# A change to a kernel

A Trainium2 kernel in Tile for eight cores. Each change is traced through the code before it is run; then its result is given, and at the end why.

## The inputs

From the reference program:

~~~python
D_MODEL = 1024
BATCH = 1
SEQ = 512
DEPTH = 1
N_HEADS = 16
N_KV_HEADS = 2
GROUP = N_HEADS // N_KV_HEADS
HEAD_DIM = 64
WINDOW = 128
BLOCK = 128
ATTN_SCALE = 1.0 / math.sqrt(HEAD_DIM)
NEG_INF = -1e30
POOL_WINDOWS = (2, 4, 8, 16)
N_POOL_GROUPS = len(POOL_WINDOWS)
POOL_GROUP = 128
POOL_W = N_POOL_GROUPS * POOL_GROUP
Q_W = N_HEADS * HEAD_DIM
KV_W = N_KV_HEADS * HEAD_DIM
IN_W = Q_W + 2 * KV_W + POOL_W + 2 * D_MODEL
SPLITS = (Q_W, Q_W + KV_W, Q_W + 2 * KV_W, Q_W + 2 * KV_W + POOL_W, Q_W + 2 * KV_W + POOL_W + D_MODEL)
PEER_HEADS = 8
N_KEYS = 128
N_EXPERTS = N_KEYS * N_KEYS
D_KEY = 256
D_HALF = D_KEY // 2
PEER_TOPK = 16
PEER_CHUNK = 128
EPS = 1e-5
kernel_name = 'hybrid_swa_pool_peer_block'
_drawn_inputs = setup_float32
def setup_float32(seed: int = 0) -> dict:
    key = jax.random.key(0)
    ks = jax.random.split(key, 16)
    f32 = jnp.float32
    L = DEPTH
    nrm = lambda k, shape, std: jax.random.normal(k, shape, f32) * std
    return {
        'x': jax.random.normal(ks[0], (BATCH, SEQ, D_MODEL), f32),
        'ln_mix_g': 1.0 + nrm(ks[1], (L, D_MODEL), 0.05),
        'w_in': nrm(ks[2], (L, D_MODEL, IN_W), D_MODEL ** -0.5),
        'b_in': nrm(ks[3], (L, IN_W), 0.02),
        'attn_sinks': nrm(ks[4], (L, N_HEADS), 0.5),
        'w_attn_up': nrm(ks[5], (L, Q_W, D_MODEL), Q_W ** -0.5),
        'w_pool_grp': nrm(ks[6], (L, N_POOL_GROUPS, POOL_GROUP, POOL_GROUP), POOL_GROUP ** -0.5),
        'pool_scale': 1.0 + nrm(ks[7], (L, POOL_W), 0.1),
        'w_pool_up': nrm(ks[8], (L, POOL_W, D_MODEL), POOL_W ** -0.5),
        'w_o': nrm(ks[9], (L, D_MODEL, D_MODEL), D_MODEL ** -0.5),
        'ln_ffn_g': 1.0 + nrm(ks[10], (L, D_MODEL), 0.05),
        'w_query': nrm(ks[11], (L, D_MODEL, PEER_HEADS * D_KEY), D_MODEL ** -0.5),
        'sub_keys': nrm(ks[12], (L, PEER_HEADS, 2, N_KEYS, D_HALF), D_HALF ** -0.5),
        'u_experts': nrm(ks[13], (L, N_EXPERTS, D_MODEL), D_MODEL ** -0.5),
        'v_experts': nrm(ks[14], (L, N_EXPERTS, D_MODEL), PEER_HEADS ** -0.5),
        'ln_final_g': 1.0 + nrm(ks[15], (D_MODEL,), 0.05),
    }
def setup_float32(seed=0):
    import zlib
    import numpy as np
    out = dict(_drawn_inputs(seed))
    spreads = {}
    factors = {'b_in': 2.749, 'attn_sinks': 8.0}
    for name, (base, spread) in spreads.items():
        noise = np.random.default_rng([zlib.crc32(name.encode()), seed]).standard_normal(out[name].shape)
        drawn = base * np.exp(spread * noise) if base else spread * noise
        out[name] = __import__('jax').numpy.asarray(drawn.astype(out[name].dtype))
    for name, factor in factors.items():
        out[name] = (out[name] * factor).astype(out[name].dtype)
    return out
def setup_inputs():
    return {k: jnp.asarray(v).astype(jnp.bfloat16) for k, v in setup_float32(0).items()}
~~~

## The kernel

This version passes the check below. Parts that the changes do not touch are left out, as marked.

~~~python
import math
import concourse.bass as bass
from concourse import mybir
BF = mybir.dt.bfloat16
F32 = mybir.dt.float32
I32 = mybir.dt.int32
F32R = mybir.dt.float32r
OP = mybir.AluOpType
AF = mybir.ActivationFunctionType
AX = mybir.AxisListType
G8 = [list(range(8))]
MESH = ("core_a", "core_b", "hbm")
NEG = -1.0e30
def input_shard_spec():
    return {
        "w_query": (None, None, MESH),
        "sub_keys": (None, MESH, None, None, None),
        "u_experts": (None, MESH, None),
        "v_experts": (None, MESH, None),
    }
def kernel(tc, ins, outs):
    nc = tc.nc
    out = outs[0]
    V, A, P, T, S = nc.vector, nc.scalar, nc.gpsimd, nc.tensor, nc.sync
    x = ins["x"][0]
    w_in = ins["w_in"][0]
    b_in = ins["b_in"]
    w_up = ins["w_attn_up"][0]
    w_grp = ins["w_pool_grp"][0]
    w_pup = ins["w_pool_up"][0]
    w_o = ins["w_o"][0]
    w_q = ins["w_query"][0]
    sub_keys = ins["sub_keys"][0]
    u_e = ins["u_experts"][0]
    v_e = ins["v_experts"][0]
    NOSYNC = mybir.DependencyInfo(mybir.DependencyClass.NoSync, mybir.DependencyReason.DATA)
    SYNC = mybir.DependencyInfo(mybir.DependencyClass.Sync, mybir.DependencyReason.DATA)
    def a2a(dst, src, pattern, stream, **kw):
        with tc.collective(replica_groups=G8, shared_outs=[dst], sems=1, stream=stream) as cc:
            (recv,) = cc.sems
            inc = cc.remote_dma_broadcast_einops(dst, src, remote_sem=recv, **{kw.pop("kind", "rearrange"): pattern}, **kw)
            cc.wait_inc(recv, inc, acquire=[dst])
    def dcol(k):
        return slice(256 * (k // 2) + k % 2, 256 * (k // 2) + 256, 2)
    class Pair:
        def __init__(self, dsts, stream):
            self.cm = tc.collective(replica_groups=G8, shared_outs=list(dsts), sems=len(dsts), stream=stream)
            self.k = len(dsts)
            self.cc = self.cm.__enter__()
            self.n = 0
        def send(self, dst, src, pattern, kind="rearrange"):
            sem = self.cc.sems[self.n]
            self.n += 1
            inc = self.cc.remote_dma_broadcast_einops(dst, src, remote_sem=sem, **{kind: pattern})
            self.cc.wait_inc(sem, inc, acquire=[dst])
            if self.n == self.k:
                self.cm.__exit__(None, None, None)
    pid_s = S.partition_id()
    pid_v = V.partition_id()
    with tc.sbuf_pool(name="c", bufs=1) as C:
        hN = C.tile([64, 4, 2, 128], F32, name="hN")
        hR = C.tile([128, 2, 64, 4], F32, name="hR")
        gfin = C.tile([64, 256], F32, name="gfin")
        uT = C.tile([128, 16, 8, 128], BF, name="uT")
        skT = C.tile([128, 2, 128], BF, name="skT")
        xcut = ((0, 2), (2, 4), (4, 8))
        xall = [C.tile([128, 8, b - a, 64], BF, name=f"xall{a}") for a, b in xcut]
        F_cm = tc.sbuf_pool(name="f", bufs=1)
        F = F_cm.__enter__()
        rG = F.tile([128, 128], BF, name="rG")
        nc.vector.memset(rG[:], 0.0)
        rA = F.tile([32, 128], BF, name="rA")
        rB = F.tile([4, 384], BF, name="rB")
        A.dma_start(out=rG[0:8, :], in_=ins["ln_mix_g"][0].rearrange("(k p) -> k p", p=128))
        xt = F.tile([128, 4, 1024], BF, name="xt")
        for t in range(4):
            S.dma_start(out=xt[:, t, :], in_=x[t * 128:(t + 1) * 128, :])
        wkv = F.tile([128, 8, 128], BF, name="wkv")
        wqz = F.tile([128, 8, 128], BF, name="wqz")
        wpz = F.tile([128, 8, 64], BF, name="wpz")
        wgt = F.tile([128, 8, 256], BF, name="wgt")
        kvh = pid_s // 4
        segs = [
            (wkv[:, :, 0:64], kvh * 64 + 1024, 64),
            (wkv[:, :, 64:128], kvh * 64 + 1152, 64),
            (wqz[:], pid_s * 128, 128),
            (wpz[:], pid_s * 64 + 1280, 64),
            (wgt[:], pid_s * 256 + 1792, 256),
        ]
        w_in3 = w_in.rearrange("(k p) n -> p k n", p=128)
        brow = uT[0:1, 11].rearrange("o k t -> o (k t)")
        gf4 = F.tile([4, 256], BF, name="gf4")
        for n_, (o, src, n) in enumerate(segs):
            S.dma_start(out=o, in_=w_in3[:, :, bass.ds(src, n)])
            if n_ == 1:
                S.dma_start(out=rA[0:30, :], in_=b_in[0].rearrange("(k p) -> k p", p=128))
                S.dma_start(out=rA[30:32, :].rearrange("h (s d) -> h s d", s=2), in_=b_in[0, 1024:1280].rearrange("(s h d) -> h s d", s=2, h=2))
                S.dma_start(out=brow[0:1, 512:528], in_=ins["attn_sinks"][0:1, :])
            if n_ == 2:
                S.dma_start(out=brow[0:1, 0:256].rearrange("o (a b) -> o a b", a=4), in_=b_in[0:1, bass.ds(pid_s * 64 + 1280, 64)].unsqueeze(1).to_broadcast([1, 4, 64]))
            if n_ == 3:
                S.dma_start(out=rB[:, 256:384], in_=ins["pool_scale"][0].rearrange("(k p) -> k p", p=128))
                S.dma_start(out=rB[:, 0:256], in_=ins["ln_ffn_g"][0].rearrange("(k p) -> k p", p=256))
        wg = F.tile([64, 128], BF, name="wg")
        S.dma_start(out=wg[:], in_=w_grp.rearrange("o p n -> (o p) n")[bass.ds(pid_s * 64, 64), :])
        wau = F.tile([128, 8, 1024], BF, name="wau")
        wau3 = w_up.rearrange("(k p) n -> p k n", p=128)
        for h in range(2):
            S.dma_start(out=wau[:, 4 * h:4 * h + 4, :], in_=wau3[:, 4 * h:4 * h + 4, :])
        wpu = F.tile([128, 4, 1024], BF, name="wpu")
        S.dma_start(out=wpu[:], in_=w_pup.rearrange("(k p) n -> p k n", p=128))
        xo = F.tile([64, 1024], BF, name="xo")
        S.dma_start(out=xo[:], in_=x[bass.ds(pid_s * 64, 64), :])
        wos = [F.tile([128, 8, 256], BF, name=f"wo{h}") for h in range(4)]
        wo3 = w_o.rearrange("(k p) n -> p k n", p=128)
        held0, held1, held2 = [], [], []
        S.dma_start(out=gf4[:], in_=ins["ln_final_g"].rearrange("(q f) -> q f", f=256))
        for h in range(4):
            ld = S.dma_start(out=wos[h][:], in_=wo3[:, :, 256 * h:256 * h + 256])
            if h >= 2:
                (held0 if h == 2 else held1).append(ld)
        u3 = u_e.rearrange("(i p) d -> p i d", p=128)
        uns = []
        def u_load(b):
            un = C.tile([128, 2, 1024], BF, name="uv", bufs=8)
            uns.append(un)
            return S.dma_start(out=un[:], in_=u3[:, 2 * b:2 * b + 2, :])
        sk = F.tile([128, 2, 128], BF, name="sk")
        held1.append(u_load(0))
        wq = C.tile([128, 8, 256], BF, name="wq")
        held1.append(u_load(1))
        held1.append(S.dma_start(out=wq[:].rearrange("p (k a) n -> p k (a n)", a=2), in_=w_q.rearrange("(k p a) n -> p k (a n)", p=128, a=2)))
        held1.append(S.dma_start(out=sk[:], in_=sub_keys[0].rearrange("s k d -> k s d")))
        EN = mybir.EngineType
        with tc.psum_pool(name="pf", bufs=1) as PF:
            ms1 = tc.manual_schedule(engines={EN.PE, EN.DVE, EN.Activation, EN.Pool})
            ms1.__enter__()
            def zt(dtype=F32):
                return PF.tile([128, 512], F32, name="z", tag="z", bufs=4)
            def tt_(shape):
                return PF.tile(shape, BF, name="t", tag="t", bufs=2)
            def smt(shape, dt=F32):
                return PF.tile(shape, dt, name="sm", tag="sm", bufs=1)
            ones_bf = C.tile([128, 128], BF, name="ones_bf")
            P.memset(ones_bf[:], 1.0)
            wide = uT[:, 12, 0:4, :].rearrange("p k t -> p (k t)")
            V.memset(wide, 0.0)
            id_bf = C.tile([128, 128], BF, name="id_bf")
            P.affine_select(id_bf[:], ones_bf[:], [[-1, 128]], OP.is_equal, 0.0, base=0, channel_multiplier=1)
            nhalf = C.tile([128, 1], F32, name="nhalf")
            P.memset(nhalf[:], -0.5)
            def warm(n):
                wps = smt([128, 512])
                for _ in range(n):
                    T.matmul(wps[:], ones_bf[:], wide, start=True, stop=True)
            kT = F.tile([128, 640], BF, name="kT")
            V.memset(kT[:, 0:128], 0.0)
            vk = F.tile([128, 5, 64], BF, name="vk")
            V.memset(vk[:, 0, :], 0.0)
            qT = F.tile([128, 512], BF, name="qT")
            w4 = F.tile([128, 4], F32, name="w4")
            for j, w in enumerate((2, 4, 8, 16)):
                P.memset(w4[:, j:j + 1], float(w))
            dio = F.tile([128, 128], F32, name="dio")
            P.iota(dio[:], [[1, 128]], base=0, channel_multiplier=-1, allow_small_or_imprecise_dtypes=True)
            tio = F.tile([128, 128], F32, name="tio")
            P.iota(tio[:], [[1, 128]], base=1, channel_multiplier=0, allow_small_or_imprecise_dtypes=True)
            pms = F.tile([128, 3, 128], BF, name="pms")
            invs = F.tile([128, 512], F32, name="invs")
            def pool_consts():
                gv = pid_v // 2
                wcol = F.tile([128, 2], F32, name="wcol")
                V.tensor_copy(wcol[:, 0:1], w4[:, bass.ds(gv, 1)])
                V.tensor_scalar(wcol[:, 1:2], wcol[:, 0:1], -128.0, None, OP.add)
                cnt = F.tile([128, 128], F32, name="cnt")
                V.tensor_scalar(cnt[:], tio[:], wcol[:, 0:1], None, OP.min)
                V.tensor_scalar(pms[:, 0, :], dio[:], wcol[:, 1:2], None, OP.is_lt)
                lt = F.tile([128, 128], F32, name="lt")
# ... lines 179 to 182 left out
            def pool_consts2(cnt, wcol):
                dg = F.tile([128, 128], BF, name="dg")
                P.tensor_tensor(dg[:], cnt[:], id_bf[:], OP.mult)
                P.tensor_tensor(pms[:, 2, :], pms[:, 1, :], dg[:], OP.subtract)
                dg2 = F.tile([128, 128], BF, name="dg2")
                P.tensor_tensor(dg2[:], id_bf[:], wcol[:, 0:1].to_broadcast([128, 128]), OP.mult)
                P.tensor_tensor(pms[:, 1, :], pms[:, 1, :], dg2[:], OP.subtract)
                P.tensor_copy(invs[:, 16:512], invs[:, 15:16].to_broadcast([128, 496]))
            xnT = F.tile([128, 8, 512], BF, name="xnT")
            gB = uT[:, 14]
            sel8 = uT[:, 13]
            P.affine_select(sel8, ones_bf[:].unsqueeze(1).to_broadcast([128, 8, 128]), [[-1, 8], [0, 128]], OP.is_equal, 0.0, base=0, channel_multiplier=1)
            xns, rss = {}, {}
            pc = pool_consts()
            warm(5)
            def sq(t):
                ss = F.tile([128, 1], F32, name="ss", bufs=4)
                if True:
                    junk = F.tile([128, 1024], BF, name="junk", tag="junk", bufs=1)
                    A.activation(junk[:], xt[:, t, :], AF.Square, accum_out=ss[:])
                else:
                    V.scalar_tensor_tensor(uT[:, 15].rearrange("p k t -> p (k t)"), xt[:, t, :], 1.0, xt[:, t, :], OP.mult, OP.mult, accum_out=ss[:])
                ms = F.tile([128, 1], F32, name="ms", bufs=4)
                P.tensor_scalar(ms[:], ss[:], 1.0 / 1024, 1e-5, OP.mult, OP.add)
                rss[t] = F.tile([128, 1], F32, name="rs", bufs=4)
                P.tensor_tensor(rss[t][:], ms[:], nhalf[:], OP.pow)
            def xn_(t):
                xns[t] = F.tile([128, 1024], BF, name="xn", tag="xn", bufs=3)
                if t == 3:
                    A.activation(xns[t][:], xt[:, t, :], AF.Copy, scale=rss[t][:])
                else:
                    V.tensor_scalar(xns[t][:], xt[:, t, :], rss[t][:], None, OP.mult)
            def xT_(t):
                tp = tt_([128, 8, 128])
                for k in range(8):
                    T.transpose(tp[:, k, :], xns[t][:, k * 128:(k + 1) * 128], id_bf[:])
                xns[t] = tp
            def ev(t):
                V.tensor_tensor(xnT[:, :, t * 128:(t + 1) * 128], xns[t][:], gB, OP.mult)
            gcols = F.tile([128, 32], BF, name="gcols")
            gcols2 = F.tile([128, 12], BF, name="gcols2")
            cB = F.tile([128, 5], F32, name="cB")
            sink = F.tile([128, 2], F32, name="sink")
            nsink = F.tile([128, 2], F32, name="nsink")
            sink16 = F.tile([128, 16], F32, name="sink16")
            gffn = gcols2[:, 0:8]
            pscf = cB[:, 4:5]
            def cols2():
                gq_ = smt([128, 3, 4], BF)
                for a in range(2):
                    T.transpose(gq_[:, a, :], rB[:, a:256:2], id_bf[0:4, 0:4])
                T.transpose(gq_[:, 2, :], rB[:, 256:384], id_bf[0:4, 0:4])
                V.tensor_copy(gcols2[:, 0:8].rearrange("p (k a) -> p a k", a=2), gq_[:, 0:2, :])
                V.tensor_copy(gcols2[:, 8:12], gq_[:, 2, :])
            def cols():
                gq_ = smt([128, 32], BF)
                T.transpose(gq_[:], rA[:], id_bf[0:32, 0:32])
                V.tensor_copy(gcols[:], gq_[:])
                V.tensor_copy(cB[:, 1:2], gcols[:, bass.ds(pid_v // 4 + 30, 1)])
                V.tensor_copy(cB[:, 0:1], gcols[:, bass.ds(pid_v, 1)])
            def sinks():
                sps = smt([128, 16])
                T.matmul(sps[:], ones_bf[0:1, :], brow[0:1, 512:528], start=True, stop=True)
                V.tensor_copy(sink16[:], sps[:])
                V.tensor_copy(sink[:], sink16[:, bass.ds(pid_v * 2, 2)])
                V.tensor_scalar(nsink[:], sink[:], -1.0, None, OP.mult)
# ... lines 249 to 251 left out
            for j in range(2):
                gp_ = PF.tile([128, 512], F32, name="z", tag="z", bufs=4)
                T.matmul(gp_[:], rG[:], sel8[:, 4 * j:4 * j + 4, :].rearrange("p k n -> p (k n)"), start=True, stop=True)
                gps_.append(gp_)
            def zk_quarter(t):
                for k in range(8):
                    T.matmul(zk0[:, t * 128:(t + 1) * 128], wkv[:, k, :], xnT[:, k, t * 128:(t + 1) * 128], start=(k == 0), stop=(k == 7))
            def gB_ev(j):
                V.tensor_copy(gB[:, 4 * j:4 * j + 4, :].rearrange("p k n -> p (k n)"), gps_[j][:])
# ... lines 261 to 269 left out
            zk0 = PF.tile([128, 512], F32, name="z", tag="z", bufs=4)
# ... lines 271 to 278 left out
            mask = F.tile([128, 256], BF, name="mask")
# ... lines 280 to 282 left out
            mask2 = F.tile([128, 2, 2, 256], BF, name="mask2")
# ... lines 284 to 292 left out
            def zhalf(w, h):
                ps = zt()
                for k in range(8):
                    T.matmul(ps[:, 0:256], w[:, k, :], xnT[:, k, 256 * h:256 * h + 256], start=(k == 0), stop=(k == 7))
                return ps
            vT = F.tile([128, 512], BF, name="vT")
            def kv_ev(h, ps):
                so_ = slice(128 + 256 * h, 384 + 256 * h)
                A.activation(kT[0:64, so_], ps[0:64, 0:256], AF.Identity, bias=cB[0:64, 1:2])
                A.activation(kT[64:128, so_], ps[0:64, 0:256], AF.Identity, bias=cB[0:64, 1:2])
            def v_ev(h, ps):
                V.tensor_scalar(vT[64:128, 256 * h:256 * h + 256], ps[64:128, 0:256], cB[64:128, 1:2], None, OP.add)
            def q_ev1(ps):
                V.tensor_scalar(qT[:, 256:512], ps[:, 0:256], cB[:, 0:1], None, OP.add)
            def q_ev(h, ps):
                A.activation(qT[:, 256 * h:256 * h + 256], ps[:, 0:256], AF.Identity, bias=cB[:, 0:1])
            def v_T(h):
                if h == 0:
                    U["vps"] = smt([128, 4, 64], BF)
                vps = U["vps"]
                for b in (2 * h, 2 * h + 1):
                    T.transpose(vps[:, b, :], vT[64:128, b * 128:(b + 1) * 128], id_bf[64:128, 64:128])
            U = {}
            id2 = F.tile([128, 128], BF, name="id2")
            bh = F.tile([128, 4], F32, name="bh")
            def small_cols():
                cols2()
                V.tensor_copy(cB[:, 2:4], gcols[:, bass.ds(pid_v * 2 + 14, 2)])
                V.tensor_copy(cB[:, 4:5], gcols2[:, bass.ds(pid_v // 2 + 8, 1)])
                V.tensor_scalar(id2[:], id_bf[:], 2.0, None, OP.mult)
                V.tensor_scalar(bh[:], cB[:, 0:4], 0.5, None, OP.mult)
            so = F.tile([128, 8, 2, 64], BF, name="so")
            def a_sc(bp):
                sps = [zt(), zt()]
                for h in range(2):
                    T.matmul(sps[h][:], id_bf[:], mask2[:, bp].rearrange("p b k -> p (b k)"), start=True, stop=False)
                    U[2 * bp + h] = sps[h][:].rearrange("p (b k) -> p b k", b=2)
                for c in range(2):
                    b = 2 * bp + c
                    for h in range(2):
                        r = slice(64 * h, 64 * h + 64)
                        T.matmul(U[2 * bp + h][:, c, :], qT[r, b * 128:(b + 1) * 128], kT[r, b * 128:b * 128 + 256], start=False, stop=(c == 1))
            def a_mx(u):
                h = u % 2
                spv = U[u]
                mx = F.tile([128, 2], F32, name="mx", bufs=2)
                V.tensor_reduce(mx[:], spv, AX.X, OP.max)
                nm = F.tile([128, 2], F32, name="nm", bufs=4)
                V.tensor_scalar(nm[:], mx[:], -0.125, nsink[:, h:h + 1], OP.mult, OP.min)
                U[u] = (spv, nm)
            def a_exp(u):
                h = u % 2
                spv, nm = U[u]
                es = F.tile([128, 2], F32, name="es", bufs=4)
                pr = F.tile([128, 2, 256], BF, name="pr", bufs=4)
                sm = F.tile([128, 2], F32, name="sm", bufs=4)
# ... lines 349 to 351 left out
                st_ = F.tile([128, 2], F32, name="st_", bufs=4)
# ... lines 353 to 355 left out
            def a_rc(u):
                es, pr, st_ = U[u]
                rc = F.tile([128, 2], F32, name="rc", bufs=4)
                V.reciprocal(rc[:], st_[:])
                U[u] = (es, pr, rc)
            def a_nrm(u):
                es, pr, sm = U[u]
                for c in range(2):
                    V.tensor_scalar(pr[:, c, :], pr[:, c, :], sm[:, c:c + 1], None, OP.mult)
            def a_T(u):
                es, pr, sm = U[u]
                pt = tt_([128, 2, 2, 128])
                for c in range(2):
                    for kb in range(2):
                        T.transpose(pt[:, c, kb, :], pr[:, c, kb * 128:(kb + 1) * 128], id_bf[:])
                U[u] = pt
            def a_Tev(u, cp=V.tensor_copy):
                pT = F.tile([128, 2, 2, 128], BF, name="pT", bufs=4)
                cp(pT[:], U[u][:])
                U[u] = pT
            def a_pv(bp):
                for c in range(2):
                    b = 2 * bp + c
                    for kb in range(2):
                        for h in range(2):
                            T.matmul(ops[64 * h:64 * h + 64, b * 128:(b + 1) * 128], vk[:, b + kb, :], U[2 * bp + h][:, c, kb, :], start=(kb == 0), stop=(kb == 1))
            s1 = F.tile([128, 8, 2, 64], BF, name="s1")
            pzs = F.tile([128, 4, 64], BF, name="pzs")
            def p_z(t0, ps):
                if ps is None:
                    ps = PF.tile([128, 512], F32, name="ops", tag="o", bufs=1)
                    T.matmul(ps[:, 0:256], ones_bf[0:1, :], brow[0:1, 0:256], start=True, stop=False)
                for t in range(t0, t0 + 2):
                    for k in range(8):
                        T.matmul(ps[:, t * 64:(t + 1) * 64], xnT[:, k, t * 128:(t + 1) * 128], wpz[:, k, :], start=False, stop=(t == 3 and k == 7))
                return ps
            def p_zev(ps):
                A.copy(pzs[:].rearrange("p a b -> p (a b)"), ps[:, 0:256])
            plT = F.tile([128, 512], BF, name="plT", tag="junk", bufs=1)
            def p_band():
                pp = zt()
                U["pp"] = pp
                for t in range(4):
                    if t:
                        T.matmul(pp[0:64, t * 128:(t + 1) * 128], pzs[:, t - 1, :], pms[:, 0, :], start=True, stop=False)
                        T.matmul(pp[0:64, t * 128:(t + 1) * 128], pzs[:, t, :], pms[:, 1, :], start=False, stop=True)
                    else:
                        T.matmul(pp[0:64, 0:128], pzs[:, 0, :], pms[:, 2, :], start=True, stop=True)
            def p_bandev():
                V.tensor_tensor(plT[0:64, :], U["pp"][0:64, :], invs[0:64, :], OP.mult)
            def p_grp():
                yg = zt()
                T.matmul(yg[:], wg[:], plT[0:64, :], start=True, stop=True)
                A.activation(so[:, :, 1, :], yg[:].rearrange("p (s t) -> p s t", s=8), AF.Copy, scale=pscf)
            def gate_mm(g, k0, n, ps):
                if ps is None:
                    ps = zt()
                for k in range(k0, k0 + n):
                    U["gmm"] = T.matmul(ps[:], wgt[:, k, 128 * g:128 * g + 128], xnT[:, k, :], start=(k == 0), stop=(k == 7))
                return ps
            def gate_ev(g, zg):
                A.activation(s1[:, :, g, :], zg[:].rearrange("p (s t) -> p s t", s=8), AF.Tanh, bias=bh[:, 2 + g:3 + g], scale=0.5)
            def gate(g):
                gate_ev(g, gate_mm(g, 0, 8, None))
            def so_ev(bp):
                return A.copy(so[:, 4 * bp:4 * bp + 4, 0, :], ops[:, 256 * bp:256 * bp + 256].rearrange("p (s t) -> p s t", s=4))
            def late(i, dep):
                tc.add_manual_dep(i.ins, dep.ins.name, SYNC, reason="Pool order")
# ... lines 424 to 457 left out
            ones_f = C.tile([128, 128], F32, name="ones_f")
            late(P.memset(ones_f[:], 1.0), x3)
            id_f = C.tile([128, 128], F32, name="id_f")
            late(P.affine_select(id_f[:], ones_f[:], [[-1, 128]], OP.is_equal, 0.0, base=0, channel_multiplier=1), x3)
            io7 = C.tile([128, 256], I32, name="io7")
            late(P.iota(io7[:], [[0, 2], [1, 128]], base=0, channel_multiplier=0), x3)
            bones = C.tile([64, 16, 4], F32, name="bones")
# ... lines 465 to 467 left out
            rep = C.tile([4, 16, 4], BF, name="rep")
            late(P.affine_select(rep[:], ones_bf[0:4, 0:64].rearrange("p (a b) -> p a b", b=4), [[0, 16], [-1, 4]], OP.is_equal, 0.0, base=0, channel_multiplier=1), x3)
            id_r = C.tile([128, 128], F32R, name="id_r")
            late(P.tensor_copy(id_r[:], id_f[:]), x3)
            a_Tev(0)
            a_rc(2)
# ... lines 474 to 483 left out
            ops = PF.tile([128, 512], F32, name="ops", tag="o", bufs=1)
# ... lines 485 to 495 left out
            ro = F.tile([128, 8, 2, 64], BF, name="ro")
            r1 = F.tile([128, 8, 2, 64], BF, name="r1")
            def flat(t):
                return t[:].rearrange("p s a t -> p s (a t)")
# ... lines 500 to 502 left out
            for ld in held0:
                tc.add_manual_dep(ld.ins, U["gmm"].ins.name, SYNC, reason="loads behind the exchange")
# ... lines 505 to 508 left out
            xoT = F.tile([128, 8, 64], BF, name="xoT")
# ... lines 510 to 512 left out
            def u_tr(n, pool=None, act=False, tag="t", mid=None, at=5, dve=False):
                for _ in range(n):
                    i = u_done[0]
                    u_done[0] += 1
                    if pool is not None:
                        up = pool.tile([128, 8, 128], BF, name=tag, tag=tag, bufs=2)
                    elif tag == "t":
                        up = PF.tile([128, 8, 128], BF, name="up", tag="t", bufs=2)
                    else:
                        up = PF.tile([128, 8, 128], BF, name="up", tag="z", bufs=4)
                    for k in range(8):
                        if k == at and mid:
                            mid()
                        T.transpose(up[:, k, :], uns[i // 2][:, i % 2, dcol(k)], id_bf[:])
# ... lines 527 to 531 left out
            for ld in held1:
                tc.add_manual_dep(ld.ins, after.ins.name, SYNC, reason="loads behind the exchange")
            ya = zt()
            yps = [zt(), zt()]
            mB = F.tile([128, 8, 64], BF, name="mB")
            mA = F.tile([128, 8, 64], BF, name="mA")
            mg = F.tile([128, 8, 64], BF, name="mg")
            hs = F.tile([128, 8, 64], BF, name="hs", tag="xn", bufs=3)
            hg = F.tile([128, 8, 64], F32, name="hg", tag="xn", bufs=3)
# ... lines 541 to 543 left out
            r1p = F.tile([128, 4, 64], BF, name="r1p")
# ... lines 545 to 555 left out
            hps = [zt(), PF.tile([128, 512], F32, name="ops", tag="o", bufs=1)]
            for hf in range(2):
                T.matmul(hps[hf][:, 0:256], id2[:], xoT[:, 4 * hf:4 * hf + 4].rearrange("p c t -> p (c t)"), start=True, stop=False)
            for ch in range(2):
                for ct in range(8):
                    for c in range(4 * ch, 4 * ch + 4):
                        T.matmul(hps[ct // 4][:, (ct % 4) * 64:(ct % 4 + 1) * 64], wos[ct // 2][:, c, dcol(ct % 2)], mg[:, c, :], start=False, stop=(ct % 4 == 3 and c == 7))
            hpv = [hps[hf][:, 0:256].rearrange("p (c t) -> p c t", c=4) for hf in range(2)]
            for hf in range(2):
# ... lines 565 to 569 left out
            def nps_mm(k0):
                for k in range(k0, k0 + 4):
                    T.matmul(nps[:], hs[:, k, :], ones_bf[:, 0:1], start=(k == 0), stop=(k == 7))
            nps_mm(0)
            u_tr(1, act=True, mid=lambda: nps_mm(4))
            hms = F.tile([64, 1], F32, name="hms")
            V.tensor_scalar(hms[:], nps[:], 1.0 / 4096, 1e-5, OP.mult, OP.add)
            for hf in range(2):
                V.scalar_tensor_tensor(hg[:, 4 * hf:4 * hf + 4], hpv[hf], 0.5, gffn[:, 4 * hf:4 * hf + 4].unsqueeze(2).to_broadcast([128, 4, 64]), OP.mult, OP.mult)
            hrs = F.tile([64, 1], F32, name="hrs")
            P.tensor_tensor(hrs[:], hms[:], nhalf[0:64, :], OP.pow)
            def hN_t(mp):
                hps = zt()
                for a in range(2):
                    T.transpose(hps[:, 128 * a:128 * a + 128], hR[:, a, 32 * mp:32 * mp + 32, :].rearrange("p t q -> p (t q)"), id_f[:])
                for i in range(2):
                    dst = hN[:, 2 * mp + i].rearrange("p a f -> p (a f)").rearrange("p (f a) -> p a f", a=2)
                    src = hps[64 * i:64 * i + 64, 0:256].rearrange("p (a f) -> p a f", a=2)
                    if mp == 0:
                        A.copy(dst, src)
                    else:
                        V.tensor_copy(dst, src)
            hN_t(0)
            gps = smt([64, 256])
            T.matmul(gps[:], rep[:].rearrange("p a b -> p (a b)"), gf4[:], start=True, stop=True)
            V.tensor_copy(gfin[:], gps[:])
            x2 = F.tile([128, 8, 64], BF, name="x2", tag="xn", bufs=3)
            ag = [xa[:].rearrange("p r k t -> p r (k t)") for xa in xall]
            last = None
            def x2_send():
                nonlocal last
                rb = zt()
                T.matmul(rb[:, 0:64], hrs[:].to_broadcast([64, 128]), id_f[0:64, 0:64], start=True, stop=True)
                ex = Pair(ag, "f")
                for n, (a, b) in enumerate(xcut):
                    sl = slice(a, b)
                    last = V.tensor_tensor(x2[:, sl], hg[:, sl], rb[:, 0:64].unsqueeze(1).to_broadcast([128, b - a, 64]), OP.mult)
                    ex.send(ag[n], x2[:, sl].rearrange("p k t -> p (k t)"), "R p f -> S p R f", "repeat")
            u_tr(1, act=True, mid=x2_send, at=4)
            def ua(b):
                return uT[:, 2 * b:2 * b + 2].rearrange("p i k t -> p i (k t)")
            def u_stage(b):
                ld = S.dma_start(out=ua(b), in_=u3[:, 2 * b:2 * b + 2, :])
                if b >= 4:
                    tc.add_manual_dep(ld.ins, moved[-1].ins.name, NOSYNC, reason="load order")
                held2.append(ld)
            def u_move(b):
                un = C.tile([128, 2, 1024], BF, name="uv", bufs=8)
                uns.append(un)
                moved.append(S.dma_start(out=un[:].bitcast(F32), in_=ua(b).bitcast(F32)))
# ... lines 620 to 632 left out
            iob = C.tile([128, 128, 16], BF, name="iob")
            late(P.iota(iob[:], [[1, 128], [0, 16]], base=0, channel_multiplier=0, allow_small_or_imprecise_dtypes=True), last)
            for ld in held2:
                tc.add_manual_dep(ld.ins, last.ins.name, SYNC, reason="loads behind the exchange")
            u_tr(1, tag="z", act=False, dve=True)
            u_tr(1, act=True)
            hN_t(1)
            skp = PF.tile([128, 2, 128], BF, name="ops", tag="o", bufs=1)
# ... lines 641 to 645 left out
        with tc.psum_pool(name="pb", bufs=1, reuse_waits="tile") as PB, tc.sbuf_pool(name="b", bufs=1, reuse_waits="tile") as B:
            v3 = v_e.rearrange("(i p) d -> p i d", p=128)
            vns = []
            def v_load(b):
                vn = C.tile([128, 2, 1024], BF, name="uv", bufs=8)
                ld = S.dma_start(out=vn[:], in_=v3[:, 2 * b:2 * b + 2, :])
                tc.add_manual_dep(ld.ins, oh_done[b // 4].ins.name, SYNC, reason="loads between the exchanges")
                vns.append(vn)
            def at():
                return PB.tile([128, 512], F32, name="a", tag="a", bufs=4)
            def st(shape, dt=F32):
                return PB.tile(shape, dt, name="s", tag="s", bufs=2)
            qh = B.tile([128, 2, 4, 8, 16], BF, name="qh")
            def xk(k):
                n = next(n for n, (a, b) in enumerate(xcut) if a <= k < b)
                return xall[n][:, :, k - xcut[n][0], :]
            def q_mm(s, a, b, qp):
                for k in range(a, b):
                    T.matmul(qp[:], wq[:, k, s * 128:(s + 1) * 128], xk(k), start=(k == 0), stop=(k == 7))
            def q_all():
                qps = [at(), at()]
                for a, b in xcut:
                    for s in range(2):
                        q_mm(s, a, b, qps[s])
                for s in range(2):
                    o_, i_ = qh[:, s].rearrange("p m r t -> p r m t"), qps[s][:].rearrange("p (r m t) -> p r m t", r=8, m=4)
                    if s == 0:
                        V.tensor_copy(o_, i_)
                    else:
                        A.copy(o_, i_)
            gl = B.tile([128, 16, 512], BF, name="gl")
            glv = gl[:].rearrange("p i (r m t) -> p i r m t", r=8, m=4)
            def u_tile(i):
                ap = at()
                for k in range(8):
                    T.matmul(ap[:], uT[:, i, k, :], xk(k), start=(k == 0), stop=(k == 7))
                A.activation(gl[:, i, :], ap[:], AF.Gelu)
            def scores(m):
                ps = st([128, 2, 128])
                for s in range(2):
                    T.matmul(ps[:, s, :], qh[:, s, m].rearrange("p r t -> p (r t)"), skT[:, s, :], start=True, stop=True)
                pk = B.tile([128, 2, 128], I32, name="pk", bufs=4)
                i = V.scalar_tensor_tensor(pk[:], ps[:].bitcast(I32), -128, io7[:].rearrange("p (s k) -> p s k", s=2), OP.bitwise_and, OP.bitwise_or)
                if m == 2:
                    for ld in held3:
                        tc.add_manual_dep(ld.ins, i.ins.name, SYNC, reason="loads between the exchanges")
                return pk
            def topk(m, pk):
                pkf = pk[:].bitcast(F32)
                top = B.tile([128, 2, 16], F32, name="top", bufs=2)
                tmp = B.tile([128, 2, 128], F32, name="tmp", bufs=2)
# ... lines 697 to 703 left out
                ij = B.tile([128, 2, 16], I32, name="ij", bufs=2)
                V.tensor_scalar(ij[:, 0, :], ti[:, 0, :], 127, 7, OP.bitwise_and, OP.logical_shift_left)
                V.tensor_scalar(ij[:, 1, :], ti[:, 1, :], 127, None, OP.bitwise_and)
                cs = B.tile([128, 100], F32, name="cs", bufs=2)
                ci = B.tile([128, 100], I32, name="ci", bufs=2)
                for (dst, src, op) in ((cs, top, OP.add), (ci, ij, OP.bitwise_or)):
                    for (o, a0, na, nb) in ((0, 0, 4, 16), (64, 4, 12, 3)):
                        V.tensor_tensor(dst[:, o:o + na * nb].rearrange("p (a b) -> p a b", a=na),
                                        src[:, 0, a0:a0 + na].unsqueeze(2).to_broadcast([128, na, nb]),
                                        src[:, 1, 0:nb].unsqueeze(1).to_broadcast([128, na, nb]), op)
                cp = B.tile([128, 100], I32, name="cp", bufs=2)
                V.scalar_tensor_tensor(cp[:], cs[:].bitcast(I32), -16384, ci[:], OP.bitwise_and, OP.bitwise_or)
                cpf = cp[:].bitcast(F32)
                fin = B.tile([128, 16], F32, name="fin", bufs=2)
                tmp2 = B.tile([128, 100], F32, name="tmp2", bufs=2)
                V.max(fin[:, 0:8], cpf)
                nm = B.tile([128, 1], F32, name="nm2", bufs=2)
# ... lines 721 to 723 left out
                th = B.tile([128, 16], F32, name="th", bufs=2)
                A.activation(th[:], fin[:], AF.Tanh, bias=nm[:], scale=0.5)
                fi = fin[:].bitcast(I32)
                se = B.tile([128, 2, 16], I32, name="se", bufs=2)
                V.tensor_scalar(se[:, 0, :], fi, 7, 127, OP.logical_shift_right, OP.bitwise_and)
                V.tensor_scalar(se[:, 1, :], fi, 127, None, OP.bitwise_and)
                sel = B.tile([128, 3, 16], BF, name="sel", bufs=2)
                V.tensor_copy(sel[:, 0:2, :], se[:])
                dn = B.tile([128, 16], F32, name="dn", bufs=2)
                V.tensor_scalar(dn[:], th[:], -1.0, 1.0, OP.mult, OP.add)
                V.reciprocal(dn[:], dn[:])
                ee = B.tile([128, 16], F32, name="ee", bufs=2)
                es = B.tile([128, 1], F32, name="es2", bufs=2)
# ... lines 737 to 739 left out
                sr = B.tile([16, 3, 8, 16], BF, name="sr", bufs=2)
# ... lines 741 to 743 left out
            def g_onehots(m, sr):
# ... lines 745 to 747 left out
                sc = B.tile([128, 3, 16], BF, name="sc", bufs=2)
                V.tensor_copy(sc[:], sp[:])
                oi = B.tile([128, 128, 16], BF, name="oi", bufs=2)
                wj = B.tile([128, 128, 16], BF, name="wj", bufs=2)
                def row(a):
                    return sc[:, a, :].unsqueeze(1).to_broadcast([128, 128, 16])
                oh_done[m] = V.tensor_tensor(wj[:], iob[:], row(1), OP.is_equal)
                V.tensor_tensor(oi[:], iob[:], row(0), OP.is_equal)
# ... lines 756 to 758 left out
            def g_part(m, oi, wj, qs):
                if m not in gst:
                    gst[m] = B.tile([128, 8, 16, 16], BF, name="gs", bufs=2)
                gsv = gst[m][:].rearrange("p s i t -> p t (s i)")
                for q in qs:
                    gp = PB.tile([128, 4, 128], F32, name="g", tag="g", bufs=2)
                    for tt in range(4):
                        t = 4 * q + tt
                        T.matmul(gp[:, tt, :], wj[:, :, t], oi[:, :, t], start=True, stop=True)
                    A.copy(gsv[:, 4 * q:4 * q + 4, :], gp[:])
            def g_send(m):
                gr = B.tile([128, 8, 256], BF, name="gr", bufs=2)
                a2a(gr[:], gst[m][:].rearrange("p s i t -> p s (i t)"), "R p S f -> S p R f", "g")
                return gr
            hhs = {}
            def hh_part(m, gr, i0, n):
                if m not in hhs:
                    hhs[m] = B.tile([128, 16, 8, 16], BF, name="hh", bufs=2)
                V.tensor_tensor(hhs[m][:, i0:i0 + n], glv[:, i0:i0 + n, :, m, :],
                                gr[:].rearrange("p r (i t) -> p i r t", i=16)[:, i0:i0 + n], OP.mult)
            vps_ = {}
            def v_mm(m, d, i0, n):
                if i0 == 0:
                    vps_[m, d] = at()
                yp_ = vps_[m, d]
                for i in range(i0, i0 + n):
                    T.matmul(yp_[:], hhs[m][:, i].rearrange("p r t -> p (r t)"), vns[i // 2][:, i % 2, d * 512:(d + 1) * 512], start=(i == 0), stop=(i == 15))
            def v_ev(m, d, ys):
                yp_ = vps_[m, d]
                if d == 0:
                    A.copy(ys[:, 0:512], yp_[:])
                else:
                    V.tensor_copy(ys[:, 512:768], yp_[:, 0:256])
                    A.copy(ys[:, 768:1024], yp_[:, 256:512])
            def y_send(m, ys):
                yr = B.tile([64, 8, 256], BF, name="yr", bufs=2)
                a2a(yr[:], ys[:], "R (S t) (q f) -> S (t q) R f", "y", sizes={"q": 4, "t": 16})
                return yr
            TS = {}
            def tail_a(m, yr):
                zp = B.tile([64, 256], F32, name="zsum", bufs=1)
                V.tensor_reduce(zp[:], yr[:].rearrange("p r f -> p f r"), AX.X, OP.add)
                z = B.tile([64, 256], F32, name="zz", bufs=2)
                V.tensor_tensor(z[:], zp[:], hN[:, m].rearrange("p a f -> p (a f)"), OP.add)
                jk = B.tile([64, 256], BF, name="jk", bufs=2)
                ss = B.tile([64, 1], F32, name="ss3", bufs=2)
                A.activation(jk[:], z[:], AF.Square, accum_out=ss[:])
                zg = B.tile([64, 256], F32, name="zg", bufs=2)
                V.tensor_tensor(zg[:], z[:], gfin[:], OP.mult)
                TS[m] = (zg, ss)
            def tail_b(m):
                zg, ss = TS[m]
                bp = st([64, 1])
                T.matmul(bp[:], bones[:].rearrange("p a b -> p (a b)"), ss[:], start=True, stop=True)
                ms = B.tile([64, 1], F32, name="ms3", bufs=2)
                V.tensor_scalar(ms[:], bp[:], 1e-5, None, OP.add)
                rs = B.tile([64, 1], F32, name="rs3", bufs=2)
                P.tensor_tensor(rs[:], ms[:], nhalf[0:64, 0:1], OP.pow)
                oo = B.tile([64, 256], BF, name="oo", bufs=2)
                V.tensor_scalar(oo[:], zg[:], rs[:], None, OP.mult)
                og = B.tile([64, 8, 256], BF, name="og", bufs=2)
                a2a(og[:], oo[:], "R p f -> S p R f", "o", kind="repeat")
                TS["st"] = S.dma_start(out=out[0].flatten().rearrange("(r m p f) -> m p r f", r=8, m=4, p=64)[m], in_=og[:])
            pmt = B.tile([128, 16], I32, name="pmt")
            P.iota(pmt[:], [[-1, 16]], base=128, channel_multiplier=1)
            selq = B.tile([128, 8, 16, 8], BF, name="selq")
            P.memset(selq[:], 0.0)
            bones8 = B.tile([128, 16, 8], F32, name="bones8")
            P.memset(bones8[:], 1.0 / 1024)
            P.affine_select(bones8[:], bones8[:], [[-8, 16], [0, 8]], OP.is_ge, 0.0, base=0, channel_multiplier=1)
            P.affine_select(bones8[:], bones8[:], [[8, 16], [0, 8]], OP.is_ge, 0.0, base=7, channel_multiplier=-1)
            wide = B.tile([64, 2, 64, 2], F32, name="wide")
            P.memset(wide[:], 0.0)
            epsc = B.tile([128, 1], F32, name="epsc")
            P.memset(epsc[:], 1e-5)
            def last_consts():
                V.tensor_scalar(pmt[:], pmt[:], 15, None, OP.bitwise_and)
                for q in range(8):
                    V.tensor_scalar(selq[:, q, :, q], pmt[:], 0, None, OP.is_equal)
                for h in range(2):
                    V.tensor_copy(wide[:, h, :, h], id_f[0:64, 0:64])
            def v_cols(ys, c0, n, mid=None):
                ps = at()
                for i in range(16):
                    if i == 8 and mid:
                        mid()
                    T.matmul(ps[:, 0:n], hhs[3][:, i].rearrange("p r t -> p (r t)"), vns[i // 2][:, i % 2, c0:c0 + n], start=(i == 0), stop=(i == 15))
                return A.copy(ys[:, c0:c0 + n], ps[:, 0:n])
            yr3 = [B.tile([128, n], BF, name=f"yr3{n}") for n in (512, 384, 128)]
            def y3_send(ys, i, c0, n):
                y3.send(yr3[i][:], ys[:, c0:c0 + n], "R (S t) f -> S (R t) f")
            def last_tail():
                zp = st([128, 128])
                for h in range(2):
                    T.matmul(zp[:], wide[:, h].rearrange("p t g -> p (t g)"), hN[:, 3, h], start=(h == 0), stop=False)
                bp = st([128, 1])
                for q in range(8):
                    i, c = (0, q) if q < 4 else (1, q - 4) if q < 7 else (2, 0)
                    T.matmul(zp[:], selq[:, q].rearrange("p t q -> p (t q)"), yr3[i][:, 128 * c:128 * c + 128], start=False, stop=(q == 7))
                gp = at()
                for h in range(2):
                    T.matmul(gp[:, 0:128], wide[:, h].rearrange("p t g -> p (t g)"), gfin[:, 128 * h:128 * h + 128], start=(h == 0), stop=(h == 1))
                g8 = B.tile([128, 128], F32, name="g8")
                V.tensor_copy(g8[:], gp[:, 0:128])
                jk = B.tile([128, 128], BF, name="jk8")
                ss = B.tile([128, 1], F32, name="ss8")
                A.activation(jk[:], zp[:], AF.Square, accum_out=ss[:])
                T.matmul(bp[:], bones8[:].rearrange("p a b -> p (a b)"), ss[:], start=True, stop=True)
                sr_ = B.tile([128, 1], F32, name="ms8")
                A.activation(sr_[:], bp[:], AF.Sqrt, bias=epsc[:])
                rs = B.tile([128, 1], F32, name="rs8")
                V.reciprocal(rs[:], sr_[:])
                oo = B.tile([128, 128], BF, name="oo8")
                V.scalar_tensor_tensor(oo[:], zp[:], rs[:], g8[:], OP.mult, OP.mult)
                og = B.tile([64, 8, 256], BF, name="og", bufs=2)
                a2a(og[:], oo[:], "R (p h) f -> S p R (h f)", "o", kind="repeat", sizes={"h": 2})
                S.dma_start(out=out[0].flatten().rearrange("(r m p f) -> m p r f", r=8, m=4, p=64)[3], in_=og[:])
            with tc.manual_schedule(engines={EN.PE, EN.DVE, EN.Activation}):
                def ut(tag="g"):
                    i = u_done[0]
                    if i >= 16:
                        return
                    u_done[0] += 1
                    up = PB.tile([128, 4, 128], F32R, name=tag, tag=tag, bufs=2)
                    un = uns[i // 2][:].bitcast(F32R)
                    for k in range(4):
                        T.transpose(up[:, k, :], un[:, i % 2, k * 128:(k + 1) * 128], id_r[:])
                    A.copy(uT[:, i, :, :].rearrange("p (k a) e -> p k a e", a=2), up[:].bitcast(BF).rearrange("p k (e a) -> p k a e", a=2))
                q_all()
                u_tile(0)
                last_consts()
                pk0 = scores(0)
                pk1 = scores(1)
                u_tile(1)
                ut()
                sr0 = topk(0, pk0)
                u_tile(2)
                ut()
                pk2 = scores(2)
                pk3 = scores(3)
                u_tile(3)
                ut()
                sr1 = topk(1, pk1)
                u_tile(4)
                oh0 = g_onehots(0, sr0)
                ut()
                u_tile(5)
                ut("s")
                u_tile(6)
                ut("s")
                g_part(0, *oh0, (0, 1))
                sr2 = topk(2, pk2)
                oh1 = g_onehots(1, sr1)
                u_tile(7)
                ut("s")
                g_part(0, *oh0, (2, 3))
                gr0 = g_send(0)
                u_tile(8)
                ut("s")
                u_tile(9)
                ut("s")
                u_tile(10)
                ut("s")
                g_part(1, *oh1, (0, 1))
                sr3 = topk(3, pk3)
                oh2 = g_onehots(2, sr2)
                u_tile(11)
                ut("s")
                g_part(1, *oh1, (2, 3))
                gr1 = g_send(1)
                for b in range(8):
                    v_load(b)
                u_tile(12)
                ut("s")
                u_tile(13)
                oh3 = g_onehots(3, sr3)
                hh_part(0, gr0, 0, 4)
                u_tile(14)
                g_part(2, *oh2, (0, 1))
                hh_part(0, gr0, 4, 4)
                hh_part(0, gr0, 8, 4)
                u_tile(15)
                g_part(2, *oh2, (2, 3))
                gr2 = g_send(2)
                hh_part(0, gr0, 12, 4)
                ys0 = B.tile([128, 1024], BF, name="ys", bufs=2)
                v_mm(0, 0, 0, 8)
                g_part(3, *oh3, (0, 1))
                v_mm(0, 0, 8, 8)
                g_part(3, *oh3, (2, 3))
                gr3 = g_send(3)
                hh_part(1, gr1, 0, 16)
                v_ev(0, 0, ys0)
                v_mm(0, 1, 0, 16)
                v_ev(0, 1, ys0)
                yr = y_send(0, ys0)
                grs = [gr0, gr1, gr2, gr3]
                for m in range(1, 4):
                    ys = B.tile([128, 1024], BF, name="ys", bufs=2)
                    v_mm(m, 0, 0, 16)
                    if m < 3:
                        hh_part(m + 1, grs[m + 1], 0, 16)
                    if m == 3:
                        A.copy(ys[:, 0:512], vps_[3, 0][:])
                        a2a(yr3[0][:], ys[:, 0:512], "R (S t) f -> S (R t) f", "y")
                        tail_a(2, yr)
                        def mid():
                            tail_b(2)
                            sqt = B.tile([64, 1], F32, name="sqt")
                            A.activation(sqt[:], ones_f[0:64, 0:1], AF.Sqrt, bias=epsc[0:64, :])
                        v_cols(ys, 512, 384, mid)
                        y3 = Pair([yr3[1][:], yr3[2][:]], "y")
                        y3_send(ys, 1, 512, 384)
                        tc.add_manual_dep(TS["st"].ins, v_cols(ys, 896, 128).ins.name, SYNC, reason="store behind the exchange")
                        y3_send(ys, 2, 896, 128)
                        last_tail()
                        break
                    v_ev(m, 0, ys)
# ... lines 977 to 983 left out
~~~

## The check

Each version is built for the chip and then run in the instruction-level simulator with its race detector on. The run must end, and the outputs must be finite and agree with the reference within bounds. A version can fail by a data race, a semaphore race, a deadlock, NaN or inf, wrong values, a read of memory that it has not written, or a refusal by the build. The simulator fills memory that was never written with NaN and refuses most reads of bytes that still belong to an earlier tile. Tile gives a tile its slot at its first write; tiles of one tag take their slots in the order in which the code first writes them, while other ready work may be reordered; a deadlock over slots is found when the kernel is built.

## Change 1, to the kernel above

~~~diff
--- before.py
+++ after.py
@@ -89,7 +89,7 @@
         ]
         w_in3 = w_in.rearrange("(k p) n -> p k n", p=128)
         brow = uT[0:1, 11].rearrange("o k t -> o (k t)")
-        gf4 = F.tile([4, 256], BF, name="gf4")
+        gf4 = C.tile([4, 256], BF, name="gf4")
         for n_, (o, src, n) in enumerate(segs):
             S.dma_start(out=o, in_=w_in3[:, :, bass.ds(src, n)])
             if n_ == 1:
@@ -827,8 +827,9 @@
             P.memset(bones8[:], 1.0 / 1024)
             P.affine_select(bones8[:], bones8[:], [[-8, 16], [0, 8]], OP.is_ge, 0.0, base=0, channel_multiplier=1)
             P.affine_select(bones8[:], bones8[:], [[8, 16], [0, 8]], OP.is_ge, 0.0, base=7, channel_multiplier=-1)
-            wide = B.tile([64, 2, 64, 2], F32, name="wide")
-            P.memset(wide[:], 0.0)
+            hN8 = B.tile([128, 128], F32, name="hN8")
+            repw = B.tile([4, 2, 16, 4, 2], BF, name="repw")
+            P.memset(repw[:], 0.0)
             epsc = B.tile([128, 1], F32, name="epsc")
             P.memset(epsc[:], 1e-5)
             def last_consts():
@@ -836,7 +837,7 @@
                 for q in range(8):
                     V.tensor_scalar(selq[:, q, :, q], pmt[:], 0, None, OP.is_equal)
                 for h in range(2):
-                    V.tensor_copy(wide[:, h, :, h], id_f[0:64, 0:64])
+                    V.tensor_copy(repw[:, h, :, :, h], rep[:])
             def v_cols(ys, c0, n, mid=None):
                 ps = at()
                 for i in range(16):
@@ -849,15 +850,14 @@
                 y3.send(yr3[i][:], ys[:, c0:c0 + n], "R (S t) f -> S (R t) f")
             def last_tail():
                 zp = st([128, 128])
-                for h in range(2):
-                    T.matmul(zp[:], wide[:, h].rearrange("p t g -> p (t g)"), hN[:, 3, h], start=(h == 0), stop=False)
+                T.matmul(zp[:], id_f[:], hN8[:], start=True, stop=False)
                 bp = st([128, 1])
                 for q in range(8):
                     i, c = (0, q) if q < 4 else (1, q - 4) if q < 7 else (2, 0)
                     T.matmul(zp[:], selq[:, q].rearrange("p t q -> p (t q)"), yr3[i][:, 128 * c:128 * c + 128], start=False, stop=(q == 7))
                 gp = at()
                 for h in range(2):
-                    T.matmul(gp[:, 0:128], wide[:, h].rearrange("p t g -> p (t g)"), gfin[:, 128 * h:128 * h + 128], start=(h == 0), stop=(h == 1))
+                    T.matmul(gp[:, 0:128], repw[:, h].rearrange("p t q a -> p (t q a)"), gf4[:, 128 * h:128 * h + 128], start=(h == 0), stop=(h == 1))
                 g8 = B.tile([128, 128], F32, name="g8")
                 V.tensor_copy(g8[:], gp[:, 0:128])
                 jk = B.tile([128, 128], BF, name="jk8")
@@ -928,6 +928,8 @@
                 gr1 = g_send(1)
                 for b in range(8):
                     v_load(b)
+                for h in range(2):
+                    S.dma_start(out=hN8[h::2, :], in_=hN[:, 3, h])
                 u_tile(12)
                 ut("s")
                 u_tile(13)
~~~

### Trace

**Step 1. The diff, hunk by hunk.**
- `gf4` moves from pool `F` to pool `C`: [4, 256] BF, 512 bytes a partition, written by one load on the S queue.
- `wide` ([64, 2, 64, 2] F32, 1024 bytes in `B`) goes. `hN8` ([128, 128] F32, 512 bytes) and `repw` ([4, 2, 16, 4, 2] BF, 512 bytes) arrive in `B`, with a Pool memset of `repw`.
- `last_consts`: two VectorE copies of `rep` into `repw` replace two copies of `id_f`.
- `last_tail`: one matmul `id_f` by `hN8` replaces two matmuls into `zp`; the `gp` matmuls take `repw` and `gf4` in place of `wide` and `gfin`.
- After the `v_load` loop: two S-queue DMAs from `hN[:, 3, h]` to `hN8[h::2, :]`.

**Step 2. Does `gf4` live and hold data until `last_tail`?** Its load stays as `S.dma_start(out=gf4[:], in_=ins["ln_final_g"].rearrange("(q f) -> q f", f=256))`, giving row q the values 256q to 256q+255. It fills all four rows. The only other user is `T.matmul(gps[:], rep..., gf4[:], ...)`. No later line writes `gf4`. In `C` it outlives the front phase and shares no tag, so the back-phase tiles that take over front-phase bytes cannot cover it. The move is what makes the late read legal.

**Step 3. Space.** While `F` and `C` coexist the move is neutral. In the back phase `C` grows by 512 bytes, and `B` loses 1024 and gains 512 + 512. A sum of the printed `C` tiles is near 93 KB (`uT` 32768, `uv` 32768, `xall` 8192, and so on). The printed `B` tiles come to roughly 106 KB. That is about 199 KB against roughly 208 KiB usable (212992 bytes), so some 13 KB remain beside unprinted tiles. Growth of 512 bytes is small, and no refusal is visible.

**Step 4. Does the residual land on the right rows?** The old `wide[:, h, t, g]` held 1 where the row equals t and g = h. So `zp` row 2t+h received `hN[t, 3, h, :]`. The new DMA for h = 0 writes partitions 0, 2, ..., 126, and for h = 1 partitions 1, 3, ..., 127. Row t = 0 goes to 0 and 1, t = 31 to 62 and 63, t = 63 to 126 and 127. Source shape is [64, 128], destination [64, 128]. The identity matmul copies row p to row p, so `zp` gets the same values.

**Step 5. Is a partition step of 2 legal for this DMA?** The one-row step on dim 0 is a rule for compute engines. For DMA, the Trainium skill's page on DMA says the partition comes from dim 0 only, and warns of later dims that step partitions. Here the pattern is dim 0 with step 2 rows, then 128 contiguous floats; only dim 0 moves partitions. The descriptors are 512-byte runs, 64 of them per DMA, so the 65,535 limit is remote. Source and destination are both F32, so no cast needs GpSimd. Neither side is PSUM. The skill does not list a ban on a stepped leading dim.

**Step 6. Are the bytes of `hN` written first, and is `hN8` complete before its read?** `hN_t(1)` writes `hN[:, 2 * mp + i]` for i = 0, 1, that is m = 2 and 3, through `V.tensor_copy`. `dst` covers 256 values: a in {0, 1}, f in 0 to 127. That call is printed in the front phase, before the DMA, and Tile derives the read-after-write wait from the two accesses to the same tile. No later line writes `hN`. The matmul in `last_tail` reads all 128 partitions of `hN8`; 64 even plus 64 odd leaves none unwritten. Tile waits on both DMAs. Their writes are disjoint row sets, so an overlap in flight would be harmless.

**Step 7. Can the new DMAs block the S queue?** They sit behind eight `v_load` calls. Those need `oh_done[0]` and `oh_done[1]`, already assigned by `g_onehots(0, ...)` and `g_onehots(1, ...)`, and `uv` slots released by the last `ut` transposes. Later `ut("s")` calls need PE, ScalarE, the `s` tag, `id_r` and the `uns` tiles that S filled earlier, nothing later from S. The new DMAs themselves need `hN` (ready) and the `hN8` slot, whose front-phase predecessors are finished tiles. Their only reader is the last matmul chain, well after. The next printed S instructions are output stores. No circle forms whichever way the scheduler places them.

**Step 8. Does `repw` reproduce the old gain spread?** `repw[:, h, :, :, h] = rep[:]`, shapes [4, 16, 4] on both sides. `rep[p, a, b]` is 1 where p = b, by `[[0, 16], [-1, 4]]` with channel multiplier 1. So `repw[q, h, t, q', a]` is 1 when q = q' and a = h. Flattened as `(t q a)`, the column is 8t + 2q + a. The two matmuls give `gp` row 8t + 2q + h = `gf4[q, 128h : 128h + 128]`. The old form gave row 2·(4t+q) + h = `gfin[4t+q, 128h : ...]`, and `gfin[4t+q]` is `gf4[q]`. For t = 15, q = 3, h = 1 both give row 127. The values are bf16 times 1 plus zero, exact in PSUM.

**Step 9. Writers and legality of `repw`.** `P.memset(repw[:], 0.0)` covers all 256 elements on four partitions; the two VectorE copies overwrite 64 each afterwards, ordered by Tile on the shared tile. No element is left unwritten. GpSimd touches SBUF only. Both matmul operands start at partition 0 with K = 4 and are BF; `id_f` and `hN8` are both F32 with K = 128. Output columns number 128, within a bank.

**Step 10. Accumulation flags.** The `zp` group now opens with one `start=True` over all 128 partitions, and the eight `selq` matmuls carry `start=False`, the last stopping at q = 7. `bp` and `gp` are other PSUM tiles, so their starts cannot clear its bits. `gp` opens at h = 0 and closes at h = 1.

**Step 11. Stale names.** The removed `wide` leaves the front-phase `wide` (a view of `uT`) bound; its user `warm` allocates from `PF`, a pool closed before the back phase. `last_tail` no longer names `wide`. `gfin` is still written for `tail_a`.

**Step 12. Weighing.** No fault was met. The riskiest new access is the interleaved write `hN8[h::2, :]`, closed by its dim 0 stepping alone and by two DMAs filling all 128 rows. What remains open is how the builder treats a stepped partition slice on DMA. The forecast is that the version passes.

Verdict before the run: it passes the check (chance of passing: 88 in 100).

### Result

The version passed the check.

## Why change 1 passed

A near version read memory that it had not written, or went out of bounds:

~~~text
concourse.bass_interp.WorkerFailure: Worker process crashed during simulation: 1 (exit code 1), 2 (exit code 1), 3 (exit code 1), 4 (exit code 1), 5 (exit code 1), 6 (exit code 1), 8 (exit code 1)
Worker 1 raised ValueError: hN8_951: access pattern [[256, 64], [1, 256]] at element offset 0, with 4-byte elements, spans bytes [0, 1024) of each partition, counted from the tensor's first byte there, but the tensor's bytes there are [0, 512). On trn2 a run past the end does not wrap into the next partition: it lands on whatever is allocated after the tensor in the same one. Keep the access inside the tensor, or allocate one tensor that covers the whole range
[cut]
~~~

From that version to this one (the hunks that bear on the fault; 4 others are left out):

~~~diff
--- before.py
+++ after.py
@@ -921,7 +929,6 @@
                 for b in range(8):
                     v_load(b)
-                S.dma_start(out=hN8[:].rearrange("(p h) f -> p h f", h=2), in_=hN[:, 3])
-                S.dma_start(out=g8[:].rearrange("(t q) f -> t q f", q=8),
-                            in_=ins["ln_final_g"].rearrange("(q f) -> q f", f=128).unsqueeze(0).to_broadcast([16, 8, 128]))
+                for h in range(2):
+                    S.dma_start(out=hN8[h::2, :], in_=hN[:, 3, h])
                 u_tile(12)
                 ut("s")
~~~

The likeliest place to break was the interleaved write that spreads the 64 rows of `hN[:, 3]` over 128 partitions of `hN8`. The near version did it in one DMA to `hN8[:].rearrange("(p h) f -> p h f", h=2)`. There the h dimension steps one whole row, 128 elements, behind the leading dimension, so it merges with f. The message shows this: pattern `[[256, 64], [1, 256]]` spans bytes [0, 1024) of each partition, while the tensor has [0, 512).

The passing version keeps the step of two rows in dimension 0 with `hN8[h::2, :]` and gives each h a DMA of its own, so no later dimension steps a row. Each of its two DMAs covers 64 partitions and 128 floats, 512 bytes, which stays inside the tile. h = 0 fills the even partitions and h = 1 the odd ones, so the `id_f` matmul reads all 128 rows written.

The rule comes from the Trainium skill's DMA page: the partition is taken from dimension 0 alone, and a run past the end does not wrap into the next partition. The message states the second half. The near version's `g8[:].rearrange("(t q) f -> t q f", q=8)` has the same form. The message does not name it; a failure there is not run. In this version `g8` is instead filled by `V.tensor_copy` from `gp`.

On a chip. No chip run of this version is shown, and a pass in the simulator leaves that open.

The trace in hindsight. The forecast was right. Step 5 decided it: "only dim 0 moves partitions", with 512-byte runs. Step 4 settled the row placement and step 6 that all 128 partitions are written. Recounted: the printed tiles come to 93,572 bytes in `C` and 106,364 in `B`, so step 3's "some 13 KB remain" holds at about 12,900 of about 212,800, before unprinted tiles. Step 3 therefore rests partly on left-out lines, and step 7's claim that the slot's predecessors "are finished tiles" is asserted without a printed line. The pass settles step 12's doubt about the stepped partition slice, along with the space and slot-order doubts.

To carry over. When a DMA interleaves rows over SBUF partitions, write out the access pattern and check that only dimension 0 steps partitions and that the later dimensions stay within one row's bytes.
